# Semaphore accounting for the last expert's down-projection weight loads, and the matching waits in the expert and overflow matmuls

A Trainium2 kernel in raw Bass, reviewed for correctness before it was run.

## The reference

~~~python
import jax, jax.numpy as jnp
from jax import lax
import numpy as np
D_MODEL = 1024
BATCH = 1
SEQ = 512
DEPTH = 1
N_META = 16
EPS = 1e-6
NEG = -1e30
M_HEADS = 8
M_DQK = 64
M_DV = 128
M_CHUNK = 64
A_HEADS = 8
A_NOPE = 128
A_ROPE = 64
A_DV = 128
Q_LORA = 256
KV_LORA = 128
ROPE_THETA = 10000.0
Q_BLOCK = 128
N_EXPERTS = 32
TOP_K = 4
D_FF = 1024
SWIGLU_ALPHA = 1.702
SWIGLU_LIMIT = 7.0
MOE_BLOCK = 128
IN_SIZES = (M_HEADS * M_DQK, M_HEADS * M_DQK, M_HEADS * M_DV, M_HEADS * M_DV,
            2 * M_HEADS, 2 * M_HEADS, Q_LORA, KV_LORA, A_ROPE, 2 * D_MODEL)
D_IN = sum(IN_SIZES)
IN_OFFSETS = tuple(int(s) for s in np.cumsum(IN_SIZES)[:-1])
kernel_name = 'hybrid_mlstm_mla_moe_encoder'
def rms_norm(x, g):
    xf = x.astype(jnp.float32)
    y = xf * lax.rsqrt(jnp.mean(xf * xf, axis=-1, keepdims=True) + EPS)
    return (y * g.astype(jnp.float32)).astype(x.dtype)
def rope(x, pos):
    half = x.shape[-1] // 2
    freqs = ROPE_THETA ** (-jnp.arange(half, dtype=jnp.float32) / half)
    ang = pos.astype(jnp.float32)[:, None] * freqs[None, :]
    cos, sin = jnp.cos(ang).astype(x.dtype), jnp.sin(ang).astype(x.dtype)
    x1, x2 = x[..., :half], x[..., half:]
    return jnp.concatenate([x1 * cos - x2 * sin, x1 * sin + x2 * cos], axis=-1)
def mlstm_scan(q, k, v, li, lf):
    B, H, Lp, _ = q.shape
    nc = Lp // M_CHUNK
    def chunks(a):
        a = a.reshape(B, H, nc, M_CHUNK, *a.shape[3:])
        return jnp.moveaxis(a, 2, 0)
    tril = jnp.tril(jnp.ones((M_CHUNK, M_CHUNK), dtype=bool))
    def step(carry, inp):
        C, n, m = carry
        qc, kc, vc, lic, lfc = inp
        b = jnp.cumsum(lfc, axis=-1)
        dmat = jnp.where(tril, b[..., :, None] - b[..., None, :] + lic[..., None, :], NEG)
        m_inter = b + m[..., None]
        m_t = jnp.maximum(m_inter, dmat.max(axis=-1))
        w = jnp.exp(dmat - m_t[..., None]) * jnp.einsum('bhtd,bhsd->bhts', qc, kc)
        s_inter = jnp.exp(m_inter - m_t)
        num = s_inter[..., None] * jnp.einsum('bhtd,bhdv->bhtv', qc, C) + jnp.einsum('bhts,bhsv->bhtv', w, vc)
        den = s_inter * jnp.einsum('bhtd,bhd->bht', qc, n) + w.sum(axis=-1)
        h = num / jnp.maximum(jnp.abs(den), jnp.exp(-m_t))[..., None]
        b_last = b[..., -1]
        g = b_last[..., None] - b + lic
        m_new = jnp.maximum(b_last + m, g.max(axis=-1))
        decay = jnp.exp(b_last + m - m_new)
        wk = jnp.exp(g - m_new[..., None])
        C_new = decay[..., None, None] * C + jnp.einsum('bhs,bhsd,bhsv->bhdv', wk, kc, vc)
        n_new = decay[..., None] * n + jnp.einsum('bhs,bhsd->bhd', wk, kc)
        return (C_new, n_new, m_new), h
    init = (jnp.zeros((B, H, q.shape[-1], v.shape[-1]), jnp.float32),
            jnp.zeros((B, H, q.shape[-1]), jnp.float32),
            jnp.zeros((B, H), jnp.float32))
    _, hs = lax.scan(step, init, (chunks(q), chunks(k), chunks(v), chunks(li), chunks(lf)))
    return jnp.moveaxis(hs, 0, 2).reshape(B, H, Lp, v.shape[-1])
def mlstm_branch(q, k, v, o_pre, i_pre, f_pre, b_i, b_f, g_norm):
    B, L, _ = q.shape
    pad = M_CHUNK - N_META
    Lp = L + pad
    def heads(a, d):
        a = a.astype(jnp.float32).reshape(B, L, M_HEADS, d)
        a = jnp.pad(a, ((0, 0), (pad, 0), (0, 0), (0, 0)))
        return a.transpose(0, 2, 1, 3)
    qh = heads(q, M_DQK) * (M_DQK ** -0.5)
    kh = heads(k, M_DQK)
    vh = heads(v, M_DV)
    valid = (jnp.arange(Lp) >= pad)[None, :, None, None]
    i_all = jnp.pad(i_pre.astype(jnp.float32).reshape(B, L, 2, M_HEADS) + b_i.astype(jnp.float32),
                    ((0, 0), (pad, 0), (0, 0), (0, 0)))
    f_all = jnp.pad(f_pre.astype(jnp.float32).reshape(B, L, 2, M_HEADS) + b_f.astype(jnp.float32),
                    ((0, 0), (pad, 0), (0, 0), (0, 0)))
    li = jnp.where(valid, i_all, NEG).transpose(0, 2, 3, 1)
    lf = jnp.where(valid, jax.nn.log_sigmoid(f_all), 0.0).transpose(0, 2, 3, 1)
    flip = lambda a: jnp.flip(a, axis=2)
    h_fwd = mlstm_scan(qh, kh, vh, li[:, 0], lf[:, 0])
    h_bwd = flip(mlstm_scan(flip(qh), flip(kh), flip(vh), flip(li[:, 1]), flip(lf[:, 1])))
    h = (h_fwd + h_bwd)[:, :, pad:]
    h = rms_norm(h, g_norm[:, None, :])
    h = h.transpose(0, 2, 1, 3).reshape(B, L, M_HEADS * M_DV).astype(q.dtype)
    return h * jax.nn.sigmoid(o_pre.astype(jnp.float32)).astype(q.dtype)
def mla_branch(cq, ckv, k_rope, w_uq, w_ukv, g_q, g_kv, pos):
    B, L, _ = cq.shape
    q = jnp.einsum('blr,rhd->bhld', rms_norm(cq, g_q), w_uq)
    q_nope, q_rope = q[..., :A_NOPE], rope(q[..., A_NOPE:], pos)
    kv = jnp.einsum('blr,rhd->bhld', rms_norm(ckv, g_kv), w_ukv)
    k_nope, v = kv[..., :A_NOPE], kv[..., A_NOPE:]
    k_r = rope(k_rope, pos)
    scale = (A_NOPE + A_ROPE) ** -0.5
    def attend(qn, qr):
        s = jnp.einsum('bhqd,bhkd->bhqk', qn, k_nope) + jnp.einsum('bhqd,bkd->bhqk', qr, k_r)
        p = jax.nn.softmax(s.astype(jnp.float32) * scale, axis=-1).astype(v.dtype)
        return jnp.einsum('bhqk,bhkd->bhqd', p, v)
    out_meta = attend(q_nope[:, :, :N_META], q_rope[:, :, :N_META])
    nb = (L - N_META) // Q_BLOCK
    def blocks(a):
        a = a[:, :, N_META:].reshape(B, A_HEADS, nb, Q_BLOCK, a.shape[-1])
        return jnp.moveaxis(a, 2, 0)
    out_real = lax.map(lambda qs: attend(qs[0], qs[1]), (blocks(q_nope), blocks(q_rope)))
    out_real = jnp.moveaxis(out_real, 0, 2).reshape(B, A_HEADS, L - N_META, A_DV)
    out = jnp.concatenate([out_meta, out_real], axis=2)
    return out.transpose(0, 2, 1, 3).reshape(B, L, A_HEADS * A_DV)
def moe(x, w_router, b_router, w1, b1, w2, b2):
    B, L, D = x.shape
    xt = x.reshape(-1, D)
    T = xt.shape[0]
    logits = (xt @ w_router).astype(jnp.float32) + b_router.astype(jnp.float32)
    top_val, top_idx = lax.top_k(logits, TOP_K)
    gates = jax.nn.softmax(top_val, axis=-1)
    n = T * TOP_K
    flat_e = top_idx.reshape(-1)
    flat_tok = jnp.repeat(jnp.arange(T, dtype=jnp.int32), TOP_K)
    flat_w = gates.reshape(-1)
    order = jnp.argsort(flat_e)
    sorted_e = flat_e[order]
    counts = jnp.bincount(flat_e, length=N_EXPERTS)
    start = jnp.cumsum(counts) - counts
    padded = (counts + MOE_BLOCK - 1) // MOE_BLOCK * MOE_BLOCK
    padded_end = jnp.cumsum(padded)
    padded_start = padded_end - padded
    dest = padded_start[sorted_e] + jnp.arange(n, dtype=jnp.int32) - start[sorted_e]
    nb = -(-n // MOE_BLOCK) + N_EXPERTS
    buf_tok = jnp.full((nb * MOE_BLOCK,), T, jnp.int32).at[dest].set(flat_tok[order])
    buf_w = jnp.zeros((nb * MOE_BLOCK,), jnp.float32).at[dest].set(flat_w[order])
    block_e = jnp.minimum(jnp.searchsorted(padded_end, jnp.arange(nb, dtype=jnp.int32) * MOE_BLOCK, side='right'),
                          N_EXPERTS - 1)
    x_pad = jnp.concatenate([xt, jnp.zeros((1, D), xt.dtype)], axis=0)
    def expert_block(args):
        toks, wts, e = args
        hid = x_pad[toks] @ w1[e] + b1[e]
        glu = jnp.minimum(hid[..., :D_FF], SWIGLU_LIMIT)
        lin = jnp.clip(hid[..., D_FF:], -SWIGLU_LIMIT, SWIGLU_LIMIT)
        act = glu * jax.nn.sigmoid(SWIGLU_ALPHA * glu) * (lin + 1)
        return (act @ w2[e] + b2[e]).astype(jnp.float32) * wts[:, None]
    yb = lax.map(expert_block, (buf_tok.reshape(nb, MOE_BLOCK), buf_w.reshape(nb, MOE_BLOCK), block_e))
    y = jnp.zeros((T + 1, D), jnp.float32).at[buf_tok].add(yb.reshape(-1, D))[:T]
    return y.astype(x.dtype).reshape(B, L, D)
def setup_inputs(seed: int = 0) -> dict:
    key = jax.random.key(seed)
    ks = jax.random.split(key, 22)
    f32 = jnp.float32
    def nrm(k, shape, scale):
        return jax.random.normal(k, shape, f32) * scale
    def gain(k, shape):
        return 1.0 + 0.02 * jax.random.normal(k, shape, f32)
    f_bias = jnp.linspace(3.0, 6.0, M_HEADS, dtype=f32)[None, None, :]
    return {
        'x': nrm(ks[0], (BATCH, SEQ, D_MODEL), 1.0),
        'meta_tokens': nrm(ks[1], (N_META, D_MODEL), 1.0),
        'norm_mix': gain(ks[2], (DEPTH, D_MODEL)),
        'w_in': nrm(ks[3], (DEPTH, D_MODEL, D_IN), D_MODEL ** -0.5),
        'm_b_i': nrm(ks[4], (DEPTH, 2, M_HEADS), 0.1),
        'm_b_f': f_bias + nrm(ks[5], (DEPTH, 2, M_HEADS), 0.1),
        'm_norm': gain(ks[6], (DEPTH, M_HEADS, M_DV)),
        'w_m_proj': nrm(ks[7], (DEPTH, M_HEADS * M_DV, D_MODEL), (M_HEADS * M_DV) ** -0.5),
        'a_w_uq': nrm(ks[8], (DEPTH, Q_LORA, A_HEADS, A_NOPE + A_ROPE), Q_LORA ** -0.5),
        'a_w_ukv': nrm(ks[9], (DEPTH, KV_LORA, A_HEADS, A_NOPE + A_DV), KV_LORA ** -0.5),
        'a_norm_q': gain(ks[10], (DEPTH, Q_LORA)),
        'a_norm_kv': gain(ks[11], (DEPTH, KV_LORA)),
        'w_a_proj': nrm(ks[12], (DEPTH, A_HEADS * A_DV, D_MODEL), (A_HEADS * A_DV) ** -0.5),
        'w_out': nrm(ks[13], (DEPTH, D_MODEL, D_MODEL), D_MODEL ** -0.5),
        'norm_ffn': gain(ks[14], (DEPTH, D_MODEL)),
        'w_router': nrm(ks[15], (DEPTH, D_MODEL, N_EXPERTS), D_MODEL ** -0.5),
        'b_router': nrm(ks[16], (DEPTH, N_EXPERTS), 0.01),
        'w1': nrm(ks[17], (DEPTH, N_EXPERTS, D_MODEL, 2 * D_FF), D_MODEL ** -0.5),
        'b1': nrm(ks[18], (DEPTH, N_EXPERTS, 2 * D_FF), 0.01),
        'w2': nrm(ks[19], (DEPTH, N_EXPERTS, D_FF, D_MODEL), D_FF ** -0.5),
        'b2': nrm(ks[20], (DEPTH, N_EXPERTS, D_MODEL), 0.01),
        'norm_final': gain(ks[21], (D_MODEL,)),
    }
def reference(x, meta_tokens, norm_mix, w_in, m_b_i, m_b_f, m_norm, w_m_proj,
              a_w_uq, a_w_ukv, a_norm_q, a_norm_kv, w_a_proj, w_out,
              norm_ffn, w_router, b_router, w1, b1, w2, b2, norm_final):
    B = x.shape[0]
    meta = jnp.broadcast_to(meta_tokens.astype(x.dtype)[None], (B, N_META, D_MODEL))
    h = jnp.concatenate([meta, x], axis=1)
    pos = jnp.arange(h.shape[1], dtype=jnp.int32)
    for l in range(DEPTH):
        u = rms_norm(h, norm_mix[l])
        z = u @ w_in[l]
        m_q, m_k, m_v, m_o, m_i, m_f, a_cq, a_ckv, a_kr, gate_pre = jnp.split(z, list(IN_OFFSETS), axis=-1)
        y_m = mlstm_branch(m_q, m_k, m_v, m_o, m_i, m_f, m_b_i[l], m_b_f[l], m_norm[l]) @ w_m_proj[l]
        y_a = mla_branch(a_cq, a_ckv, a_kr, a_w_uq[l], a_w_ukv[l], a_norm_q[l], a_norm_kv[l], pos) @ w_a_proj[l]
        gates = jax.nn.sigmoid(gate_pre.astype(jnp.float32)).astype(h.dtype)
        mixed = gates[..., :D_MODEL] * y_m + gates[..., D_MODEL:] * y_a
        h = h + mixed @ w_out[l]
        h = h + moe(rms_norm(h, norm_ffn[l]), w_router[l], b_router[l], w1[l], b1[l], w2[l], b2[l])
    return rms_norm(h, norm_final)[:, N_META:]
_drawn_inputs = setup_inputs
def setup_inputs(seed=0):
    import zlib
    import numpy as np
    out = dict(_drawn_inputs(seed))
    spreads = {}
    factors = {'m_b_i': 22.425,
     'a_norm_q': 5.521,
     'a_norm_kv': 4.253,
     'b1': 21.918,
     'b2': 25.136,
     'norm_final': 7.527,
     'm_norm': 6.429,
     'norm_ffn': 2.782,
     'b_router': 3.472}
    for name, (base, spread) in spreads.items():
        noise = np.random.default_rng([zlib.crc32(name.encode()), seed]).standard_normal(out[name].shape)
        drawn = base * np.exp(spread * noise) if base else spread * noise
        out[name] = __import__('jax').numpy.asarray(drawn.astype(out[name].dtype))
    for name, factor in factors.items():
        out[name] = (out[name] * factor).astype(out[name].dtype)
    return out
~~~

## The kernel before

This version failed with a semaphore race:

~~~text
SemaphoreRace: PE (I-5256) waits for semaphore $222 chunk_in8 >= 496, which can be met by SP (I-371) (incremented it to 496) and also by SP (I-395) (incremented it to 512): on hardware the wait may pass after either.
~~~

Parts that the change does not touch are left out, as marked.

~~~python
import numpy as np
from contextlib import ExitStack
import concourse.bass as bass
from concourse import mybir
F32 = mybir.dt.float32
BF16 = mybir.dt.bfloat16
I32 = mybir.dt.int32
ALU = mybir.AluOpType
ACT = mybir.ActivationFunctionType
AX = mybir.AxisListType
P = 128
D = 1024
KT = D // P
T = 512
META = 16
MT = T // P
TK = T + META
H = 8
PAIRS = H // 2
DQK, DV = 64, 128
NOPE, ROPE, ADV = 128, 64, 128
QL, KVL = 256, 128
E = 32
TOPK = 4
FF = 1024
BANK = 512
SLOT = 2048
SLOTS = 12
NEG = -1e30
EPS = 1e-6
C_Q, C_K, C_V, C_O = 0, 512, 1024, 2048
C_IF, C_CQ, C_CKV, C_KR, C_G = 3072, 3104, 3360, 3488, 3552
C_MISC = C_G - C_IF
CAP = 96
TT = CAP // 32
QR = D // 4
NQ = 18
MAXOVER = T * TOPK // (CAP + 1)
OVW = 24
SPARE = CAP
PLANES = TOPK
ROUND = 12582912.0
AT_H, AT_END = MT + 1, 2 * MT + 1
ACT_ML, DVE_ML, DVE_AT, DVE_MX = 24, 41, 30, 1
K_ID, K_ONE, K_MF, K_MB, K_US, K_IO, K_EPS, K_HALF, K_QTR, K_SEL, K_KNO, K_END = 0, 128, 256, 384, 512, 640, 672, 673, 674, 676, 708, 836
def constant_tables():
# ... lines 47 to 64 left out
    rope = np.stack([np.tile(cos, (4, 1)), np.concatenate([sin, -sin, sin, -sin])], 1)
# ... lines 66 to 102 left out
def build(ctx, nc, x, meta, norm_mix, w_in, m_b_i, m_b_f, m_norm, w_m_proj, w_uq, w_ukv, a_norm_q,
          a_norm_kv, w_a_proj, w_out, norm_ffn, w_router, b_router, w1, b1, w2, b2, norm_final,
          c_table, c_rope, c_rope_k, c_perm, c_pair, c_spare, c_token, out):
    def sb(name, cols, dt=F32, rows=P):
        return ctx.enter_context(nc.sbuf_tensor(name, [rows, cols], dt))
    def sem(name):
        return ctx.enter_context(nc.semaphore(name))
    def dram(name, shape, dt):
        return nc.dram_tensor(name, shape, dt, kind="Internal").ap()
    def view(t, at, *dims):
        n = 1
        for d in dims:
            n *= d
        v = t[:, at:at + n]
        if len(dims) == 2:
            v = v.rearrange("p (a b) -> p a b", a=dims[0])
# ... lines 119 to 168 left out
    PS = ctx.enter_context(nc.psum_tensor("PS", [P, 8, BANK], F32))
# ... lines 170 to 179 left out
    KA = 280
    pe_misc = sem("pe_misc")
    CKV_DONE, IF_DONE, SUM_KV_DONE, CQ_DONE, KR_DONE, SUM_Q_DONE, GATES_TURNED = range(1, 8)
# ... lines 183 to 212 left out
    AT_TOKEN = 2 * TT * E + 2 * TT + 2 * MT * TOPK
# ... lines 214 to 225 left out
    g_all_ready, pe_gT, gT_ready, pe_b2, sum_added = map(sem, ("g_all_ready", "pe_gT", "gT_ready", "pe_b2", "sum_added"))
    chunk_in = [sem(f"chunk_in{c}") for c in range(SLOTS)]
    xg_in, y_out = [[sem(f"{name}{n}") for n in range(2)] for name in ("xg_in", "y_out")]
    idx_ready, xgT_ready, w1_used, w2_used, pe_hid, hid_used = map(sem, (
# ... lines 230 to 236 left out
    BY_DVE = [TOPK, TOPK, TOPK - 1, TOPK]
    ROWS0_DONE, TOTALS_DONE = MT + 1, MT + 2
    POS = [6, 6, 6, 0]
# ... lines 240 to 245 left out
    HALF = TK // 2
# ... lines 247 to 260 left out
    ORDER = (0, 1, 2, MT, 3)
    wq_s, wk_s = view(ring, slot(0), KT, P), view(ring, slot(0) + KT * P, KT, P)
    wv_s, wo_s = view(ring, slot(1), KT, 2 * DV), view(ring, slot(2), KT, 2 * DV)
    DEC = 9 * T
# ... lines 265 to 268 left out
    def diagonal(hh, d):
        at = slot(3) + hh * DEC + d * 5 * T
        return view(ring, at, MT, T + P)[:, :, 0:P]
    m_bc = view(ring, slot(8), 2, 2, T)
    v_sb = view(ring, slot(9), MT + 1, 2, DV + 1)
# ... lines 274 to 297 left out
    planes = [view(ring, slot(n), TOPK, D) for n in (8, 10, 4, 6)]
    w2_last = [view(ring, slot(n), 2, D) for n in range(4)]
    y_over = view(at_sb, 0, TT, QR)
    tab_by = tab_dram.rearrange("(p q e) v -> p q e v", p=32, q=NQ)
# ... lines 302 to 317 left out
    FREE = 2 * D + 13 * MT * E
# ... lines 319 to 336 left out
    CHUNK_SLOT = [0, 1, 2, 3, 8, 9, 10, 11, 4, 5, 6, 7]
    w1_c = [view(ring, slot(CHUNK_SLOT[c]), 2, FF) for c in range(8)]
    done = [planes[m][:, 0, :] for m in range(MT)]
    w2_c = [view(ring, slot(CHUNK_SLOT[8 + c]), 2, D) for c in range(4)]
    w1v = w1.rearrange("e (p k) n -> p e k n", p=P)
    w2v = w2.rearrange("e (p k) n -> p e k n", p=P)
    def bank(b):
        return PS[:, b, :]
# ... lines 345 to 359 left out
    def _(sp):
        def load_x(m):
            dst, src = (xs[:, m, :], x[m * P:(m + 1) * P, :]) if m < MT else (meta_sb[0:META, :], meta)
            sp.dma_start(dst, src).then_inc(x_tile_in[m], 16)
        load_x(0)
        sp.dma_start(ct[:, :], c_table).then_inc(const_in, 16)
        load_x(1)
        load_x(MT)
        load_x(2)
        sp.dma_start(w_misc[:, :, C_CKV - C_IF:], win[:, :, C_CKV:C_G]).then_inc(ck_in, 16)
        load_x(3)
        sp.dma_start(w_misc[:, :, 0:C_CKV - C_IF], win[:, :, C_IF:C_CKV]).then_inc(misc_in, 16)
        sp.dma_start(rope_k, c_rope_k).then_inc(rope_in, 16)
        sp.dma_start(perm, c_perm).then_inc(rope_in, 16)
        def load_ml(i, again):
            if again:
                sp.wait_ge(pe_k, i)
            sp.dma_start(wq_s, win[:, :, bass.ds(i * P + C_Q, P)]).then_inc(ml_w[0], 16)
            sp.dma_start(wk_s, win[:, :, bass.ds(i * P + C_K, P)]).then_inc(ml_w[0], 16)
            if again:
                sp.wait_ge(pe_v, i)
            sp.dma_start(wv_s, win[:, :, bass.ds(i * (2 * DV) + C_V, 2 * DV)]).then_inc(ml_w[1], 16)
            if again:
                sp.wait_ge(pe_o, i * 2)
            sp.dma_start(wo_s, win[:, :, bass.ds(i * (2 * DV) + C_O, 2 * DV)]).then_inc(ml_w[2], 16)
        load_ml(0, False)
        with sp.Fori(1, PAIRS) as i:
            load_ml(i, True)
        sp.wait_ge(pe_k, PAIRS)
        def load_at(i, again):
            if again:
                sp.wait_ge(pe_av2, i)
            for k in range(2):
                for c, w0, w in ((0, 0, NOPE), (2 * NOPE, NOPE, ROPE)):
                    sp.dma_start(w_q[:, k, c:c + 2 * w].rearrange("p (h n) -> p h n", h=2),
                                 wuq[:, k, bass.ds(i * 2, 2), w0:w0 + w]).then_inc(at_w, 16)
            sp.dma_start(w_kv, wukv[:, bass.ds(i * (2 * (NOPE + ADV)), 2 * (NOPE + ADV))]).then_inc(at_w, 16)
        def load_gates(par, n, src, at, j):
            sp.dma_start(w_f[par][n], src[:, :, bass.ds(j * P + at, P)]).then_inc(gx_w[2 * par + n], 16)
        load_at(0, False)
        sp.wait_ge(decay_ready, 2 * PAIRS)
        sp.dma_start(rope_q, c_rope[:, :, 0:T]).then_inc(rope_in, 16)
        sp.wait_ge(pe_pv, 2 * PAIRS)
        for par in range(2):
            load_gates(par, 0, win, C_G, par)
            load_gates(par, 1, wmp, 0, par)
        with sp.Fori(1, PAIRS) as i:
            load_at(i, True)
            for par in range(2):
                for n in range(2):
                    sp.wait_ge(pe_g, i * 4 + (2 * par + n - 3))
                    passed(sp)
                    load_gates(par, n, (win, wmp)[n], (C_G, 0)[n], i * 2 + par)
        for par in range(2):
            for n in range(2):
                sp.wait_ge(pe_g, 4 * PAIRS + 2 * par + n - 3)
                load_gates(par, n, (win, wap)[n], (C_G + D, 0)[n], par)
        sp.wait_ge(ao_ready, H + 1)
        sp.dma_start(w_o, wop).then_inc(wo_in, 16)
        with sp.Fori(1, KT // 2) as i:
            for par in range(2):
                for n in range(2):
                    sp.wait_ge(pe_g, i * 4 + (4 * PAIRS + 2 * par + n - 3))
                    passed(sp)
                    load_gates(par, n, (win, wap)[n], (C_G + D, 0)[n], i * 2 + par)
        sp.wait_ge(mix_ready, 2 * KT + 1)
        sp.dma_start(gain_f, norm_ffn.partition_broadcast(P)).then_inc(gains_in, 16)
        sp.dma_start(gain_l, norm_final.partition_broadcast(P)).then_inc(gains_in, 16)
        def load_w1(k, e):
            sp.dma_start(w1_c[k].rearrange("p c n -> p (c n)"),
                         w1v[:, bass.ds(e, 1), k, :].rearrange("p e n -> p (e n)")).then_inc(chunk_in[k], 16)
        def load_w2(c, e, dst=w2_c):
            sp.dma_start(dst[c].rearrange("p k n -> p (k n)"),
                         w2v[:, bass.ds(e, 1), 2 * c:2 * c + 2, :].rearrange("p e k n -> p (e k n)")).then_inc(chunk_in[8 + c], 16)
        def load_up(i, e):
            for k in range(KT):
                if k < KT - 1:
                    sp.wait_ge(w1_used, i * (KT - 1) + (k + 2 - KT))
                else:
                    sp.wait_ge(pe_hid, i)
                load_w1(k, e)
        def load_down(i, e):
            for c in range(4):
                if c < 3:
                    sp.wait_ge(w2_used, i * 3 + (c - 2))
                else:
                    sp.wait_ge(pe_y, i)
                load_w2(c, e)
        for k in range(KT):
            load_w1(k, 0)
        def store_xt(m):
            sp.wait_ge(xt_ready, m + 1)
            sp.dma_start(xt_rows[m * P:(m + 1) * P, :], xt[:, m, :]).then_inc(xt_stored, 16)
        for m in range(MT - 1):
            store_xt(m)
            if m == 1:
                sp.wait_ge(placed, 16 * 2 * TOPK)
                for j in range(4):
                    sp.dma_start(tab0[32 * j:32 * j + 32], tab_by[:, 0:TT, 0, :]).then_inc(tab0_in, 16)
        store_xt(MT - 1)
        sp.wait_ge(pe_h, 2 * MT)
        sp.wait_ge(placed, 16 * MT * TOPK)
        for j in range(2):
            sp.dma_start(tab[32 * j:32 * j + 32].rearrange("p q e v -> p (q e v)"),
                         tab_by[:, 0:TT].rearrange("p q e v -> p (q e v)")).then_inc(tab_in, 16)
        for c in range(4):
            load_w2(c, 0)
        load_up(1, 1)
        with sp.Fori(2, E) as i:
            load_up(i, i)
            load_down(i - 1, i - 1)
        for c in range(4):
            sp.wait_ge(w1_used, (E - 1) * (KT - 1) + c + 1)
            load_w2(c, E - 1, w2_last)
        for n in range(2):
            sp.wait_ge(y_out[n], 24 * E - 48)
        over = overflow(sp)
        for m in range(MT):
            if m == 0:
                sp.wait_ge(w1_used, (E - 1) * (KT - 1) + 6)
            elif m == 1:
                sp.wait_ge(pe_hid, E)
            elif m == 2:
                sp.wait_ge(w2_used, (E - 2) * 3 + 2)
            else:
                sp.wait_ge(pe_y, E - 1)
            sp.dma_start(planes[m], y_by[:, :, m, :]).then_inc(x_tile_in[m], 16)
        def store_out(m, n):
            sp.wait_ge(out_ready, n * MT + m + 1)
            sp.dma_start(out[m * P:(m + 1) * P, :], done[m]).then_inc(out_stored, 16)
        for m in range(MT):
            store_out(m, 0)
        with sp.If(over > 0):
            sp.wait_ge(out_stored, 16 * MT)
            for m in range(MT):
                sp.dma_start(acc_rows[m * P:(m + 1) * P, :], xs[:, m, :]).then_inc(xt_stored, 16)
            sp.wait_ge(xt_stored, 32 * MT)
            with sp.Fori(0, over) as n:
                sp.wait_ge(y_out[0], n * 48 + (24 * E - 48))
                expert = sp.value_load(over_i[0:1, bass.ds(n, 1)], min_val=0, max_val=E - 1)
                first = sp.value_load(over_i[0:1, bass.ds(n + OVW, 1)], min_val=0, max_val=NQ - TT)
                for j in range(4):
                    sp.dma_start(tab_ov[32 * j:32 * j + 32], tab_by[:, bass.ds(first, TT), bass.ds(expert, 1), :].rearrange("p q e v -> p q (e v)")).then_inc(tabo_in, 16)
                load_up(n + E, expert)
                load_down(n + E, expert)
            sp.wait_ge(y_out[0], over * 48 + (24 * E - 48))
            for m in range(MT):
                sp.dma_start(xs[:, m, :], acc_rows[m * P:(m + 1) * P, :]).then_inc(xt_stored, 16)
            for m in range(MT):
                store_out(m, 1)
            sp.wait_ge(out_stored, 32 * MT)
        sp.wait_ge(out_stored, 16 * MT)
    @block.gpsimd
    def _(pool):
        st = Steps(pool, pool_steps)
        with nc.allow_non_contiguous_dma(reason="small vectors turned to columns"):
            pool.dma_start(g_q, a_norm_q.rearrange("(k p) -> p k", p=P)).then_inc(small_in, 16)
            pool.dma_start(g_kv, a_norm_kv.rearrange("(k p) -> p k", p=P)).then_inc(small_in, 16)
            pool.dma_start(g_m, m_norm.rearrange("h p -> p h")).then_inc(small_in, 16)
            st.alone(nc.gpsimd.memset(gate_bias, 0.0))
            for d in range(2):
                pool.dma_start(gate_bias[32 * d:32 * d + H, :], m_b_i[d].rearrange("(h a) -> h a", a=1)).then_inc(small_in, 16)
                pool.dma_start(gate_bias[64 + 32 * d:64 + 32 * d + H, :], m_b_f[d].rearrange("(h a) -> h a", a=1)).then_inc(small_in, 16)
        st.did(nc.gpsimd.memset(w_if, 0.0))
        pool.wait_ge(const_in, 16)
        for n, m in enumerate(ORDER):
            r = P if m < MT else META
            pool.wait_ge(sumsq_x, n + 1)
            st.alone(nc.gpsimd.tensor_scalar(rstd[0:r, m:m + 1], ss[0:r, m:m + 1], 1.0 / D, EPS, ALU.mult, ALU.add))
            nc.gpsimd.tensor_tensor(rstd[0:r, m:m + 1], rstd[0:r, m:m + 1], half_col[0:r, :], ALU.pow).then_inc(rstd_ready, 1)
        by = "p k (n c) -> p k n c"
        w_by = w_if.rearrange(by, n=4)
        pool.wait_ge(ck_in, 16)
        pool.wait_ge(misc_in, 16)
        st.did(nc.gpsimd.tensor_copy(w_by[:, :, :, 0:H], w_misc[:, :, 0:4 * H].rearrange(by, n=4)))
        st.did(nc.gpsimd.tensor_copy(w_by[:, :, :, H:H + 16], w_misc[:, :, C_KR - C_IF:C_G - C_IF].rearrange(by, n=4)))
        st.settle()
        pool.sem_inc(pad_ready, 1)
        st.alone(nc.gpsimd.memset(zeros, 0.0))
        def clear_plane(k):
            pool.dma_start(y_by[:, bass.ds(k, 1), :, :].rearrange("p k m n -> p (k m) n"),
                           zeros.unsqueeze(1).broadcast_to([P, MT, D])).then_inc(spare_zeroed, 16)
        pool.dma_start(acc_rows[T:T + SPARE, :], zeros[0:SPARE, :]).then_inc(spare_zeroed, 16)
        base = st.end()
# ... lines 544 to 548 left out
        def norms(i):
            st = Steps(pool, pool_steps, i * 2 + base, 2)
            for hh in range(2):
                for d in range(2):
                    src = m_dram[bass.ds(i * 2 + (32 * d + hh), 1), :]
                    pool.dma_start(m_bc[:, hh, d, :], src.partition_broadcast(P)).then_inc(ml_m, 16)
            clear_plane(i)
# ... lines 556 to 625 left out
        def add_rows(idx):
            for t in range(TT):
                pool.indirect_dma_start(out=acc_dram, out_offset=bass.IndirectOffsetOnAxis(ap=idx[:, t:t + 1], axis=0),
                                        in_=y_over[:, t, :], in_offset=None, compute_op=ALU.add).then_inc(y_out[0], 16)
        def gather_expert(n, e, at):
            pool.wait_ge(xgT_ready, e - 1)
            passed(pool)
            nc.gpsimd.tensor_copy(idx_g[n].unsqueeze(2), idx4[:, :, bass.ds(e, 1)]).then_inc(idx_ready, 1)
            pool.wait_ge(idx_ready, at)
            passed(pool)
            gather(n, [idx_g[n][:, t:t + 1] for t in range(TT)])
        def put_expert(n, e, at, again=True):
            pool.wait_ge(y_ready, e + 2)
            if again:
                pool.wait_ge(y_out[n], (e - n) * 24)
            passed(pool)
            nc.gpsimd.tensor_copy(idx_s[n].unsqueeze(2), put4[:, :, bass.ds(e, 1)]).then_inc(idx_ready, 1)
            pool.wait_ge(idx_ready, at)
            passed(pool)
            put_rows(n, idx_s[n])
# ... lines 646 to 679 left out
    def _(act):
# ... lines 681 to 683 left out
        for n, m in enumerate(ORDER):
            r = P if m < MT else META
            src = xs[:, m, :] if m < MT else meta_sb[0:META, :]
            act.wait_ge(x_tile_in[m], 16)
            act.wait_ge(sumsq_x, n)
# ... lines 689 to 796 left out
        for m in range(1, MT):
            if m < MT - 1:
                turned_gates(m - 1)
                turned_h(m)
            else:
                turned_h(m)
                turned_gates(m - 1)
# ... lines 804 to 811 left out
        def sigmoid(e):
            copied_b1(e)
            act.wait_ge(g_ready, e + 1)
            nc.scalar.activation(s_sb, g_sb, ACT.Sigmoid, scale=1.702).then_inc(s_ready, 1)
        def y_rows(e, n, stored, dst=None):
            act.wait_ge(pe_y, e + 1)
            if stored is not None:
                act.wait_ge(y_out[n], stored)
            nc.scalar.copy(y_sb[n] if dst is None else dst, PS[:, Y_BANK:Y_BANK + TT, 0:QR]).then_inc(y_ready, 1)
        def select(n, column):
            nc.scalar.copy(b1_sel[n][:, :], column.broadcast_to([P, 32])).then_inc(b1_selected, 1)
# ... lines 823 to 835 left out
        with act.Fori(1, E // 2 - 2) as i:
            for n in range(2):
                sigmoid(i * 2 + (1 + n))
                select(1 - n, ct[:, bass.ds(i * 2 + (K_SEL + 3 + n), 1)])
                y_rows(i * 2 + n, n, i * 48)
        sigmoid(E - 3)
# ... lines 842 to 857 left out
        with act.If(over > 0):
            with act.Fori(0, over) as n:
                act.wait_ge(pe_hid, n + E)
                select(0, ct[:, bass.ds(act.value_load(over_i[0:1, bass.ds(n, 1)], min_val=0, max_val=E - 1) + K_SEL, 1)])
                sigmoid(n + E)
                y_rows(n + E, 0, n * 48 + (24 * E - 48), y_over)
# ... lines 864 to 868 left out
    def _(dve):
# ... lines 870 to 874 left out
        def gated(i, hh):
            dve.wait_ge(pe_t, i * 2 + (hh + 1))
            nc.vector.scalar_tensor_tensor(hmT[:, bass.ds(i * 2 + hh, 1), :], bank(5 + hh).unsqueeze(1), g_pair[:, hh:hh + 1],
                                           o_sb[:, hh:hh + 1, :], ALU.mult, ALU.mult).then_inc(t_used, 1)
        def turned(n, g):
            m = ORDER[n]
            c, w = (m * P, P) if m < MT else (T, META)
            src = bank(2 * (n % 2) + g)[:, 0:4 * w].rearrange("p (a b) -> p a b", a=4)
            gain = g_mix[:, 4 * g:4 * g + 4].unsqueeze(2).broadcast_to([P, 4, w])
            dve.wait_ge(pe_ut, 2 * n + g + 1)
            nc.vector.tensor_tensor(uT[:, 4 * g:4 * g + 4, c:c + w], src, gain, ALU.mult).then_inc(ut_ready, 1)
        for n, m in enumerate(ORDER):
            r = P if m < MT else META
            src = xs[:, m, :] if m < MT else meta_sb[0:META, :]
            dve.wait_ge(rstd_ready, n + 1)
            dve.wait_ge(x_tile_in[m], 16)
# ... lines 891 to 962 left out
        def ml_pair(i, before):
            st = Steps(dve, dve_steps, i * DVE_ML + base, DVE_ML)
            st.did(nc.vector.tensor_copy(a_pair, a_by[:, :, :, bass.ds(i * 2, 2)]))
            st.did(nc.vector.tensor_copy(em_pair, em_by[:, :, :, bass.ds(i * 2, 2)]))
            st.settle()
            dve.wait_ge(ml_m, i * 64 + 64)
            for hh in range(2):
                for d, msk in enumerate((mask_f, mask_b)):
                    for j in range(MT):
                        dst = (dec_f, dec_b)[d](hh, j)[:, j * P:(j + 1) * P]
                        nc.vector.scalar_tensor_tensor(dst, m_bc[:, hh, d, j * P:(j + 1) * P], a_pair[:, j, d, hh:hh + 1], msk,
                                                       ALU.add, ALU.min).then_inc(diag_ready, 1)
            dve.wait_ge(pe_k, i + 1)
# ... lines 976 to 979 left out
            if before:
                for hh in range(2):
                    gated(i - 1, hh)
                dve.wait_ge(t_used, i * 2 + 1)
            st.did(nc.vector.tensor_copy(g_pair, g_m[:, bass.ds(i * 2, 2)]))
            dve.wait_ge(pe_v, i + 1)
            for n in range(2):
# ... lines 987 to 989 left out
            for j in range(MT + 1):
                for hh in range(2):
                    dve.wait_ge(pe_s, i * 10 + (2 * j + hh + 1))
                    s = bank(2 * (j % 3) + hh)
                    if j < MT:
                        f, b = dec_f(hh, j)[:, j * P:T], dec_b(hh, j)[:, 0:(j + 1) * P]
                        st.did(nc.vector.tensor_tensor(f, s[:, j * P:T], f, ALU.mult))
                        nc.vector.tensor_tensor(b, s[:, 0:(j + 1) * P], b, ALU.mult).then_inc(s_used, 1)
                    else:
                        f = dec_f(hh, j)
                        nc.vector.tensor_tensor(f, s, f, ALU.mult).then_inc(s_used, 1)
# ... lines 1001 to 1033 left out
        with dve.Fori(0, PAIRS) as i:
# ... lines 1035 to 1056 left out
            def gate_mix(par):
                dve.wait_ge(pe_g, i * 4 + (2 * par + 2))
                st.settle()
                nc.vector.tensor_tensor(mixT[:, bass.ds(i * 2 + par, 1), :], bank(7).unsqueeze(1), sg[:, par:par + 1, :], ALU.mult).then_inc(mix_ready, 1)
            for m in range(MT):
                if m == 2:
# ... lines 1063 to 1079 left out
            for hh in range(2):
                dve.wait_ge(pe_ao, i * 2 + (hh + 1))
                nc.vector.tensor_copy(attT[:, bass.ds(i * 2 + hh, 1), :], bank(4 + hh).unsqueeze(1)).then_inc(ao_ready, 1)
            dve.wait_ge(ao_ready, i * 2 + 3)
            st.end()
        base += DVE_AT * PAIRS
        with dve.Fori(0, KT // 2) as i:
            st = Steps(dve, dve_steps, i * (2 * DVE_MX) + base, 2 * DVE_MX)
            for par in range(2):
# ... lines 1089 to 1092 left out
                st.settle()
                mix = mixT[:, bass.ds(i * 2 + par, 1), :]
                nc.vector.tensor_tensor(mix, mix, mix_tmp.unsqueeze(1), ALU.add).then_inc(mix_ready, 1)
            st.end()
        base += DVE_MX * KT
        st = Steps(dve, dve_steps, base)
        V = nc.vector
# ... lines 1100 to 1140 left out
        def first_rows():
            V_ = PS[:, 5, 0:2 * TT].rearrange("p (t v) -> p t v", t=TT)
# ... lines 1143 to 1236 left out
        V.tensor_copy(over_i[:, 2 * OVW:2 * OVW + 1], cum_over[:, E - 1:E]).then_inc(table_ready, 1)
        def activate(e, gates, following=None, before=None, at=0):
            st = Steps(dve, expert_steps, e * 2 if before is None else before, 2)
            dve.wait_ge(pe_hid, e + 1)
            dve.wait_ge(b1_copied, e + 1)
            V.tensor_tensor(hid_sb, PS[:, at:at + TT, :], b1_row.unsqueeze(1).broadcast_to([P, TT, 2 * QR]), ALU.add).then_inc(hid_used, 1)
            dve.wait_ge(hid_used, e + 1)
            V.tensor_scalar(g_sb, hid_sb[:, :, 0:QR], 7.0, None, ALU.min).then_inc(g_ready, 1)
# ... lines 1245 to 1256 left out
        for e in range(2):
            activate(e, lambda t: tab[:, t, e, 1:2], (e, 96), at=Y_BANK * (1 - e))
        with dve.Fori(1, E // 2 - 1) as i:
            for n in range(2):
                activate(i * 2 + n, lambda t: tab[:, t, bass.ds(i * 2 + n, 1), 1], (n, i * 48 + 96))
        activate(E - 2, lambda t: tab[:, t, E - 2, 1:2])
        dve.wait_ge(token_in, 16)
# ... lines 1264 to 1313 left out
    def _(pe):
        pe.wait_ge(const_in, 16)
        def turn_u(n):
            r = P if ORDER[n] < MT else META
            pe.wait_ge(un_ready, n + 1)
            for g in range(2):
# ... lines 1320 to 1383 left out
        def ml_pair(i, before):
# ... lines 1385 to 1387 left out
            if before:
                with_u(bank(0), wq_s).then_inc(pe_q, 1)
            else:
                up_to(bank(0), wq_s, 0, T, range(4))
                sum_cq()
# ... lines 1393 to 1396 left out
            if before:
                turn_h(i - 1)
            else:
                turn_gates()
            pe.wait_ge(ml_w[1], i * 16 + 16)
# ... lines 1402 to 1429 left out
            for hh in range(2):
                if hh == 0:
                    pe.wait_ge(s_used, i * 10 + 9)
                else:
                    pe.wait_ge(oexp_ready, i * 2 + 2)
                for m in range(MT):
# ... lines 1436 to 1452 left out
        def fill(i, par, n, k0, k1):
            if k0 == 0:
                pe.wait_ge(gx_w[2 * par + n], i * 16 + 16)
                if n == 0:
                    pe.wait_ge(mix_ready, i * 2 + (par + 1))
                else:
                    pe.wait_ge(gexp_ready, i * 2 + (par + 1))
            src = (uT[:, :, 0:T], hmT)[n]
# ... lines 1461 to 1464 left out
        def att_pair(i, filled=0):
# ... lines 1466 to 1483 left out
            def turn_p(m):
# ... lines 1485 to 1488 left out
                for hh in range(2):
                    for j in range(MT):
                        at = hh * (TK + META) + j * P
                        last = nc.tensor.transpose(PS[:, 4 + hh, j * P:(j + 1) * P], pair[:, at:at + P], ident)
                    if hh == 1:
                        last = nc.tensor.transpose(PS[0:2 * META, 6, m * P:(m + 1) * P], pair[:, T:TK + META], ident)
# ... lines 1495 to 1526 left out
        with pe.Fori(0, KT // 2) as i:
            for par in range(2):
                for n in range(2):
                    pe.wait_ge(gx_w[2 * par + n], i * 16 + (16 * PAIRS + 16))
                    if n == 0:
                        pe.wait_ge(mix_ready, i * 2 + (KT + par))
                    else:
                        pe.wait_ge(ao_ready, H + 1)
                    src = (uT[:, :, 0:T], attT)[n]
# ... lines 1536 to 1541 left out
            for k in range(4 * half, 4 * half + 4):
                last = nc.tensor.matmul(bank(2 * (m % 2) + c), mixT[:, k, m * P:(m + 1) * P], w_o[:, k, c * BANK:(c + 1) * BANK], start=k == 0, stop=k == KT - 1)
            if half == 1:
                last.then_inc(pe_h, 1)
        def turn_h(m):
            pe.wait_ge(h_out, 2 * m + 2)
            for g in range(2):
                for k in range(4):
                    last = nc.tensor.transpose(PS[:, 4 + g, k * P:(k + 1) * P], xs[:, m, (4 * g + k) * P:(4 * g + k + 1) * P], ident)
                last.then_inc(pe_xt, 1)
        def logits(m):
            if m:
                pe.wait_ge(pos_used, m)
            pe.wait_ge(xtT0_ready, m + 1)
            pe.wait_ge(xtT_ready, m + 1)
            group(pe, PS[:, 6, 0:E], [(xtT[m % 2][:, k, :], w_r[:, k, :]) for k in range(KT)]).then_inc(pe_lg, 1)
        def positions(m):
            if m < MT - 1:
                pe.wait_ge(sel_ready, m + 1)
            for n in range(m):
                nc.tensor.matmul(PS[:, POS[m], E:2 * E], ones, sel[:, n, :], start=n == 0, stop=False)
            pe.wait_ge(sel_ready, m + 1)
            nc.tensor.matmul(PS[:, POS[m], E:2 * E], before, sel[:, m, :], start=m == 0, stop=True).then_inc(pe_pos, 1)
        def turn_gates(m):
            pe.wait_ge(g_all_ready, m + 1)
            if m:
                pe.wait_ge(gT_ready, m)
            nc.tensor.matmul(PS[E * m:E * m + E, 7, 0:P], ex[:, m, :], ident, start=True, stop=True).then_inc(pe_gT, 1)
        def bias2(c):
            for m in range(MT):
                nc.tensor.matmul(bank(B2_BANK[c][m]), gT[E * m:E * m + E, :], b2_sb[E * m:E * m + E, c * BANK:(c + 1) * BANK], start=True, stop=True).then_inc(pe_b2, 1)
        pe.wait_ge(wr_in, 128)
        pe.wait_ge(wrg_ready, 1)
        for m in range(MT):
            project(m, 0, 0)
            if m >= 2:
                turn_gates(m - 2)
            if m >= 1:
                turn_h(m - 1)
            project(m, 0, 1)
            if m >= 1:
                logits(m - 1)
            project(m, 1, 0)
            project(m, 1, 1)
            if m >= 1:
                positions(m - 1)
        last = MT - 1
        turn_h(last)
        turn_gates(last - 1)
        logits(last)
        positions(last)
        pe.wait_ge(mine0_ready, 2)
        for t in range(TT):
            for n in range(2):
                for j in range(4):
                    row = nc.tensor.matmul(PS[32 * j:32 * j + 32, 5, 2 * t:2 * t + 2], mine0[:, n, 32 * t:32 * t + 32], token1[:, n, :], start=n == 0, stop=n == 1)
        row.then_inc(pe_pos, 1)
        pe.wait_ge(pos_used, MT)
        group(pe, PS[:, 6, 2 * E:3 * E], [(ones, sel[:, n, :]) for n in range(MT)]).then_inc(pe_pos, 1)
        turn_gates(last)
        def up_start(e, n, same_banks=True):
            pe.wait_ge(b1_selected, e + 1)
            if same_banks:
                pe.wait_ge(hid_used, e)
            pe.wait_ge(b1_copied, e)
            passed(pe)
            for j in range(4):
                last = nc.tensor.matmul(PS[32 * j:32 * j + 32, B1_BANK, :].rearrange("p (c n) -> p c n", c=2), b1_sel[n][:, :],
                                 b1_by[:, :, j * QR:(j + 1) * QR], start=True, stop=True)
            last.then_inc(pe_b1, 1)
        def up(e, n, k, at=0):
            pe.wait_ge(chunk_in[k], e * 16 + 16)
            for t in range(TT):
                for j in range(4):
                    last = nc.tensor.matmul(PS[32 * j:32 * j + 32, at + t, :].rearrange("p (c n) -> p c n", c=2), xgT[n][:, k, 32 * t:32 * t + 32],
                                            w1_c[k][:, :, j * QR:(j + 1) * QR], start=k == 0, stop=k == KT - 1)
            last.then_inc(pe_hid if k == KT - 1 else w1_used, 1)
        def down(e, w2_in=w2_c):
            pe.wait_ge(actT_ready, e + 1)
            pe.wait_ge(y_ready, e + 1)
            for k in range(KT):
                if k % 2 == 0:
                    pe.wait_ge(chunk_in[8 + k // 2], e * 16 + 16)
                for t in range(TT):
                    for j in range(4):
                        last = nc.tensor.matmul(PS[32 * j:32 * j + 32, Y_BANK + t, 0:QR], actT[:, k, 32 * t:32 * t + 32],
                                                w2_in[k // 2][:, k % 2, j * QR:(j + 1) * QR], start=k == 0, stop=k == KT - 1)
                if k % 2 == 1:
                    last.then_inc(pe_y if k == KT - 1 else w2_used, 1)
        def step(e, n, same_banks=True):
            pe.wait_ge(xgT_ready, e + 1)
            up_start(e, n, same_banks)
            for k in range(KT):
                up(e, n, k)
            down(e - 1)
        pe.wait_ge(gT_ready, MT)
        pe.wait_ge(xtT_ready, MT)
        pe.wait_ge(xtT0_ready, MT)
        pe.wait_ge(idx4_ready, 1)
        pe.wait_ge(pos_used, MT + 1)
        bias2(0)
        pe.wait_ge(h_out, 2 * MT)
        bias2(1)
        pe.wait_ge(b1_ready, 3)
        pe.wait_ge(sum_added, MT)
        up_start(0, 0, False)
        pe.wait_ge(xgT_ready, 1)
        for k in range(KT):
            up(0, 0, k, Y_BANK)
        pe.wait_ge(sum_added, 2 * MT)
        step(1, 1, False)
        step(2, 0)
        with nc.Fori(1, E // 2 - 1, engines=[pe.engine], head_slot={pe.engine: 0}) as i:
            step(i * 2 + 1, 1)
            step(i * 2 + 2, 0)
        step(E - 1, 1)
        def rows_of(m, n):
            for t in range(TT):
                for j in range(4):
                    r = slice(32 * j, 32 * j + 32)
                    last = nc.tensor.matmul(PS[:, 4 * (m % 2) + j, 0:QR], mine[n][r, t, m * P:(m + 1) * P], y_sb[n][r, t, :],
                                            start=n + t == 0, stop=BY_DVE[m] == TOPK and n + t == TT)
            return last
        pe.wait_ge(mine_ready, 2 * TT)
        pe.wait_ge(hid_used, E)
        pe.wait_ge(y_ready, E)
        rows_of(0, 0)
        down(E - 1, w2_last)
        pe.wait_ge(y_ready, E + 1)
        pe.wait_ge(b1_copied, E)
        for m in range(MT):
            if m >= 2:
                pe.wait_ge(last_added, m - 1)
            if m:
                rows_of(m, 0)
            last = rows_of(m, 1)
            if BY_DVE[m] < TOPK:
                pe.wait_ge(x_tile_in[m], 32)
                for j in range(4):
                    last = nc.tensor.matmul(PS[:, 4 * (m % 2) + j, 0:QR], ident, planes[m][:, TOPK - 1, j * QR:(j + 1) * QR],
                                            start=False, stop=True)
            last.then_inc(pe_last, 1)
        over = overflow(pe)
        with pe.If(over > 0):
            pe.wait_ge(last_added, MT)
            with pe.Fori(0, over) as n:
                pe.wait_ge(y_ready, n + (E + 1))
                pe.wait_ge(xgT_ready, n + (E + 1))
                up_start(n + E, 0)
                for k in range(KT):
                    up(n + E, 0, k)
                down(n + E)
_CORE = ["norm_mix", "w_in", "m_b_i", "m_b_f", "m_norm", "w_m_proj", "a_w_uq", "a_w_ukv", "a_norm_q",
         "a_norm_kv", "w_a_proj", "w_out", "norm_ffn", "w_router", "b_router", "w1", "b1", "w2", "b2"]
def kernel(**inputs):
    import concourse.bacc as bacc
    from concourse.bass_utils import run_bass_kernel_spmd
    nc = bacc.Bacc("TRN2", target_bir_lowering=False, num_devices=1)
    arrays = {"x": np.ascontiguousarray(inputs["x"])[0], "meta_tokens": np.ascontiguousarray(inputs["meta_tokens"])}
    for name in _CORE:
        arrays[name] = np.ascontiguousarray(inputs[name])[0]
    arrays["norm_final"] = np.ascontiguousarray(inputs["norm_final"])
    arrays.update(constant_tables())
    args = [nc.dram_tensor(f"in_{n}", a.shape, mybir.dt.from_np(a.dtype), kind="ExternalInput").ap() for n, a in arrays.items()]
    out = nc.dram_tensor("out_dram", (T, D), F32, kind="ExternalOutput").ap()
    program(nc, *args, out)
    r = run_bass_kernel_spmd(nc, [{f"in_{n}": a for n, a in arrays.items()}], core_ids=[0])
    return r.results[0]["out_dram"].reshape(1, T, D)
~~~

## The change

The last expert's w2 goes into ring slots 0 to 3, which its own w1 chunks have just vacated, so it can be loaded before the previous expert's down projection has finished. The change counts those four loads on the semaphores of those slots, `chunk_in[0..3]`, instead of on `chunk_in[8..11]`. The next increment of each semaphore then always follows the wait on the one before it. The last `down` and the overflow passes get adjusted thresholds to match the moved counts.

~~~diff
--- before.py
+++ after.py
@@ -427,11 +427,11 @@
         sp.dma_start(gain_l, norm_final.partition_broadcast(P)).then_inc(gains_in, 16)
         def load_w1(k, e):
             sp.dma_start(w1_c[k].rearrange("p c n -> p (c n)"),
                          w1v[:, bass.ds(e, 1), k, :].rearrange("p e n -> p (e n)")).then_inc(chunk_in[k], 16)
-        def load_w2(c, e, dst=w2_c):
+        def load_w2(c, e, dst=w2_c, at=8):
             sp.dma_start(dst[c].rearrange("p k n -> p (k n)"),
-                         w2v[:, bass.ds(e, 1), 2 * c:2 * c + 2, :].rearrange("p e k n -> p (e k n)")).then_inc(chunk_in[8 + c], 16)
+                         w2v[:, bass.ds(e, 1), 2 * c:2 * c + 2, :].rearrange("p e k n -> p (e k n)")).then_inc(chunk_in[at + c], 16)
         def load_up(i, e):
             for k in range(KT):
                 if k < KT - 1:
                     sp.wait_ge(w1_used, i * (KT - 1) + (k + 2 - KT))
@@ -469,9 +469,9 @@
             load_up(i, i)
             load_down(i - 1, i - 1)
         for c in range(4):
             sp.wait_ge(w1_used, (E - 1) * (KT - 1) + c + 1)
-            load_w2(c, E - 1, w2_last)
+            load_w2(c, E - 1, w2_last, 0)
         for n in range(2):
             sp.wait_ge(y_out[n], 24 * E - 48)
         over = overflow(sp)
         for m in range(MT):
@@ -1608,21 +1608,21 @@
             for j in range(4):
                 last = nc.tensor.matmul(PS[32 * j:32 * j + 32, B1_BANK, :].rearrange("p (c n) -> p c n", c=2), b1_sel[n][:, :],
                                  b1_by[:, :, j * QR:(j + 1) * QR], start=True, stop=True)
             last.then_inc(pe_b1, 1)
-        def up(e, n, k, at=0):
-            pe.wait_ge(chunk_in[k], e * 16 + 16)
+        def up(e, n, k, at=0, w2_before=0):
+            pe.wait_ge(chunk_in[k], e * 16 + (16 + (16 * w2_before if k < 4 else 0)))
             for t in range(TT):
                 for j in range(4):
                     last = nc.tensor.matmul(PS[32 * j:32 * j + 32, at + t, :].rearrange("p (c n) -> p c n", c=2), xgT[n][:, k, 32 * t:32 * t + 32],
                                             w1_c[k][:, :, j * QR:(j + 1) * QR], start=k == 0, stop=k == KT - 1)
             last.then_inc(pe_hid if k == KT - 1 else w1_used, 1)
-        def down(e, w2_in=w2_c):
+        def down(e, w2_in=w2_c, at=8, elsewhere=0):
             pe.wait_ge(actT_ready, e + 1)
             pe.wait_ge(y_ready, e + 1)
             for k in range(KT):
                 if k % 2 == 0:
-                    pe.wait_ge(chunk_in[8 + k // 2], e * 16 + 16)
+                    pe.wait_ge(chunk_in[at + k // 2], e * 16 + (16 - 16 * elsewhere))
                 for t in range(TT):
                     for j in range(4):
                         last = nc.tensor.matmul(PS[32 * j:32 * j + 32, Y_BANK + t, 0:QR], actT[:, k, 32 * t:32 * t + 32],
                                                 w2_in[k // 2][:, k % 2, j * QR:(j + 1) * QR], start=k == 0, stop=k == KT - 1)
@@ -1665,9 +1665,9 @@
         pe.wait_ge(mine_ready, 2 * TT)
         pe.wait_ge(hid_used, E)
         pe.wait_ge(y_ready, E)
         rows_of(0, 0)
-        down(E - 1, w2_last)
+        down(E - 1, w2_last, 0, -1)
         pe.wait_ge(y_ready, E + 1)
         pe.wait_ge(b1_copied, E)
         for m in range(MT):
             if m >= 2:
@@ -1688,10 +1688,10 @@
                 pe.wait_ge(y_ready, n + (E + 1))
                 pe.wait_ge(xgT_ready, n + (E + 1))
                 up_start(n + E, 0)
                 for k in range(KT):
-                    up(n + E, 0, k)
-                down(n + E)
+                    up(n + E, 0, k, 0, 1)
+                down(n + E, elsewhere=1)
 _CORE = ["norm_mix", "w_in", "m_b_i", "m_b_f", "m_norm", "w_m_proj", "a_w_uq", "a_w_ukv", "a_norm_q",
          "a_norm_kv", "w_a_proj", "w_out", "norm_ffn", "w_router", "b_router", "w1", "b1", "w2", "b2"]
 def kernel(**inputs):
     import concourse.bacc as bacc
~~~

## The check

The check is the build for the chip, then a run in the instruction-level simulator with its race detector on. The run must end, and the outputs must be finite and agree with the reference within bounds. The ways it can end:

A. it passes
B. a data race: two accesses to the same memory (SBUF, PSUM or DRAM) that nothing orders, a PSUM bank conflict among them
C. a semaphore race: a wait that different increments can meet, or an increment or clear that is not ordered with a wait and can change what the wait sees
D. deadlock or hang: instructions wait on each other for ever, whether the build finds the cycle, the simulator stops, or the run times out
E. NaN or inf turns up in an output or on the way
F. wrong values: finite, but they differ from the reference by more than the check allows
G. a read of memory that was never written or still holds another tile's data, or an access out of bounds
H. the build refuses the kernel: no space, an operand or instruction that the hardware rules do not allow, or a check of the builder such as low-precision accumulation
I. the chip stops the program with an error

## The review, before the run

**The old race.** `chunk_in[8]` reached 496 with expert 30's w2. It reached 512 with the `w2_last` load, which waited only on `w1_used`. Nothing placed that second DMA after PE's wait for 496 in `down(E - 2)`. The DMA skill page says two DMAs in flight on one semaphore make an intermediate threshold meaningless, so the report was sound.

**New increments on `chunk_in[0..3]`.**
- `load_w1` runs for e = 0 (prologue), 1 (`load_up(1, 1)`) and 2..31 (loop). That is 32 loads, so each semaphore reaches 512.
- `load_w2(c, E - 1, w2_last, 0)` then brings semaphores 0..3 to 528.
- PE's wait in `up(31, k)` is 31·16+16 = 512.
- The load to 528 follows `sp.wait_ge(w1_used, (E - 1) * (KT - 1) + c + 1)`, which is 217+c+1. Only the last matmul of `up(31, c)` brings the count there, and that matmul comes after PE's wait on `chunk_in[c]`. The index c matches k, so all four semaphores are ordered.
- The same wait protects the data, because slot c has been read by then.

**The last `down`.** `down(E - 1, w2_last, 0, -1)` waits for 31·16 + (16+16) = 528 on `chunk_in[0 + k // 2]`. The indices are 0..3 and the value equals the total. The next increment, to 544, belongs to the overflow path. SP reaches it only after `out_stored`, which follows `out_ready` and the final sums, and PE does those after this `down`. No second increment can meet the wait.

**`chunk_in[8..11]`.** Loads are e = 0, then `load_down(i - 1, i - 1)` for i = 2..31, which gives e = 1..30. That is 31 loads, or 496. `down(30)` waits for 496, and nothing further arrives before the overflow path.

**Overflow trip n, with e = 32+n.**
- `chunk_in[0..3]` stands at 528+16(n+1) = 16e+32. `up(n + E, 0, k, 0, 1)` waits for 16e+32 when k < 4.
- `chunk_in[4..7]` stands at 512+16(n+1) = 16e+16, and the wait is 16e+16.
- `chunk_in[8..11]` stands at 496+16(n+1) = 16e. `down(n + E, elsewhere=1)` waits for 16e+0.
- Successive trips stay ordered by `w1_used`, `pe_hid`, `w2_used` and `pe_y`, whose counts are unchanged. All 32 `down` calls still add three to `w2_used` and one to `pe_y`.

**Arguments.** `up(0, 0, k, Y_BANK)` still binds `at`. `step` passes neither new argument. `at` in `down` selects only the semaphore, and the output still uses `Y_BANK + t`. Adding a zero constant to a loop expression already occurs in `load_up` at k = 6.

**Progress.** SP issues the `w2_last` loads once `up(31, 0..3)` are done. Those need only loads issued earlier, so there is no cycle. The `y_out` waits follow, at 720 = 15 puts of 48 for each parity, and do not depend on the last `down`.

**Memory.**
- The planes use slots 8–11 and 4–7. Each load waits for the last reader: `up(31, 5)`, `pe_hid` at E, `w2_used` at 92, and `pe_y` at 31. They do not overlap `w2_last`.
- A w1 chunk and a w2 chunk are both 2048 columns, so the slots fit.
- `rows_of(0, 0)` writes banks 0–3 after `hid_used` reaches E. `activate` raises that only after `b1_copied`, so the projection and bias banks are free.

**Numerics.** No arithmetic, shape or dtype changes.

**Least trusted place.** The old report came late, at expert 30, so the tail after it may never have been judged: `down(E - 1)`, `rows_of`, the plane loads and the overflow branch. Parts of that tail on DVE, ACT and Pool are not shown. A hidden wait for 512 on `chunk_in[8..11]` would hang, but only PE is seen reading weights, and every shown wait agrees.

Chances: A 0.79, B 0.04, C 0.07, D 0.03, E 0.01, F 0.03, G 0.01, H 0.01, I 0.01.

Forecast: A.

## The result

The version passed the check. It also gave the right result on a Trainium2 chip.

## Why

The earlier run decides what was wrong. PE's wait for 496 on `chunk_in[8]` is the one in `down(30)`, since 30·16 + 16 = 496. In `step(31)` that `down` comes after all eight `up(31, k)`. The old `w2_last` load waited only for `w1_used`, which `up(31, 0)` had already raised to 218. So the increment to 512 could arrive before PE had passed its wait for 496.

**The moved increments.** `chunk_in[0..3]` receive 32 w1 loads and reach 512. The `w2_last` load c brings semaphore c to 528. It stands behind `sp.wait_ge(w1_used, (E - 1) * (KT - 1) + c + 1)`, which is 218 + c. Seven increments per expert put that count exactly at `up(31, c)`, whose matmuls follow `pe.wait_ge(chunk_in[k], ...)` for 512 with k = c. The same line therefore orders the new increment after the old wait, and the new data after the last read of the slot.

The match of c and k carries the fix. With an offset of 4 in place of 0, load c would raise `chunk_in[4 + c]` after `up(31, c)` only, while PE might not yet have passed its wait for 512 there. That would bring back the same kind of race (not run).

**The last `down`.** `down(E - 1, w2_last, 0, -1)` waits for 31·16 + 32 = 528, the full count. With `elsewhere` left at 0 the wait would be 512, already met by expert 31's w1, and the matmul could start before w2 had landed (not run). The next increment, to 544, belongs to the overflow branch. The loads in it stand behind `sp.wait_ge(out_stored, 16 * MT)`, and the printed store of the output waits for `out_ready`.

**The semaphores that lost a load.** `chunk_in[8..11]` receive expert 0 and then experts 1 to 30, which is 31 loads and 496. The last printed wait outside the overflow branch is `down(30)` for 496. No later load shares the semaphore before the overflow branch.

**The overflow counts.** For e = 32 + n, the first four semaphores stand at 528 + 16(n+1) = 16e + 32, the next four at 16e + 16, and the last four at 16e. `up(n + E, 0, k, 0, 1)` and `down(n + E, elsewhere=1)` ask for exactly these values. Without `elsewhere=1`, trip 0 would wait for 528 where only 512 arrives, and PE would stop. Without `w2_before`, the wait for 528 would already have been met by the `w2_last` load (neither run).

**Reuse of the slots.** The planes go to slots 8 to 11 and 4 to 7, while `w2_last` holds 0 to 3. Each plane load waits for the last reader: `w1_used` at 223, `pe_hid` at 32, `w2_used` at 92 and `pe_y` at 31. These lines are unchanged.

**What is not settled.** The run with the race detector on ended with right values, so the path it took holds. Nothing printed says whether `over` was above zero for the drawn inputs. If it was zero, the overflow branch rests on the counts above alone. The earlier report named one race, and no shown run says whether the old tail had others. The passing run shows that the tail as it stands has none the detector finds on the path taken.

## On a chip

This version also gave the right result on a Trainium2 chip, but one right run does not cover every arrival order of the DMA engines. The Trainium skill's page "DMA: Bandwidth & Descriptors" says that a DMA's engines add to its semaphore separately, and that two DMAs in flight on one semaphore can let a wait pass early. That the moved loads avoid this rests on the `w1_used` waits in the code, not on timing.

## The review in hindsight

The forecast was right. The deciding step was: "Only the last matmul of `up(31, c)` brings the count there, and that matmul comes after PE's wait on `chunk_in[c]`." It showed that the new increment is ordered after the old wait on the very semaphore that took it over, index by index. Counting the totals alone would not have shown that.

Working out all three groups of overflow thresholds was equally needed, because moving one load shifts the first group up by 16 and the last group down by 16. The worry over the tail of the kernel was fair as a risk, and the run has now closed it for the path taken. One gap remains: the review gave the overflow counts without saying that a passing run might never enter that branch.

## What to carry to other kernels

When a DMA's increment moves to another semaphore, and an earlier DMA on that semaphore can still be in flight, check that the wait in front of the moved DMA can be met only after the consumer has passed its previous wait on the new semaphore, index by index. Then recount every later threshold on both semaphores: the one that gained an increment rises and the one that lost it falls, in conditional tails too. A wait that protects the buffer does not by itself protect the semaphore, as the earlier version showed: its load waited for the slot to be free and still raced on the count.
